# A change to a kernel

A Trainium2 kernel in Tile. Each change is traced through the code before it is run; then its result is given, and at the end why.

## The reference

~~~python
import math
import jax, jax.numpy as jnp
from jax import lax
import numpy as np
D_MODEL = 1024
BATCH = 1
SEQ = 1024
DEPTH = 1
CHUNK = 64
Q_BLOCK = 128
GLA_HEADS = 4
GLA_DK = 128
GLA_DV = 256
GLA_LOWRANK = 16
GLA_GATE_TEMP = 16.0
MLA_HEADS = 8
MLA_Q_LORA = 384
MLA_KV_LORA = 256
MLA_NOPE = 128
MLA_ROPE = 64
MLA_V = 128
ROPE_THETA = 10000.0
D_FF = ((8 * D_MODEL // 3 + 255) // 256) * 256
NORM_EPS = 1e-6
IN_SPLITS = (
    GLA_HEADS * GLA_DK,
    GLA_HEADS * GLA_DK,
    GLA_HEADS * GLA_DV,
    GLA_HEADS * GLA_DV,
    GLA_LOWRANK,
    MLA_Q_LORA,
    MLA_KV_LORA,
    MLA_ROPE,
)
D_IN = sum(IN_SPLITS)
GLA_WIDTH = GLA_HEADS * GLA_DV
MLA_WIDTH = MLA_HEADS * MLA_V
kernel_name = "hybrid_gla_mla_gated_sandwich_block"
def rms_norm(x, g):
    xf = x.astype(jnp.float32)
    y = xf * lax.rsqrt(jnp.mean(xf * xf, axis=-1, keepdims=True) + NORM_EPS)
    return (y * g.astype(jnp.float32)).astype(x.dtype)
def rope_tables(positions):
    inv_freq = 1.0 / (ROPE_THETA ** (jnp.arange(0, MLA_ROPE, 2, dtype=jnp.float32) / MLA_ROPE))
    ang = positions.astype(jnp.float32)[..., None] * inv_freq
    return jnp.cos(ang), jnp.sin(ang)
def apply_rope(x, cos, sin):
    half = x.shape[-1] // 2
    x1 = x[..., :half].astype(jnp.float32)
    x2 = x[..., half:].astype(jnp.float32)
    out = jnp.concatenate([x1 * cos - x2 * sin, x2 * cos + x1 * sin], axis=-1)
    return out.astype(x.dtype)
def gla_branch(h_q, h_k, h_v, h_g, h_a, w_a2, b_a2, gla_norm):
    B, S, _ = h_q.shape
    n_chunks = S // CHUNK
    f32 = jnp.float32
    q = h_q.reshape(B, S, GLA_HEADS, GLA_DK).astype(f32) * (GLA_DK ** -0.5)
    k = h_k.reshape(B, S, GLA_HEADS, GLA_DK).astype(f32)
    v = h_v.reshape(B, S, GLA_HEADS, GLA_DV).astype(f32)
    log_a = jax.nn.log_sigmoid((h_a @ w_a2 + b_a2).astype(f32)) / GLA_GATE_TEMP
    log_a = log_a.reshape(B, S, GLA_HEADS, GLA_DK)
    def to_chunks(t):
        return t.reshape(B, n_chunks, CHUNK, GLA_HEADS, t.shape[-1]).transpose(1, 0, 3, 2, 4)
    q, k, v, log_a = to_chunks(q), to_chunks(k), to_chunks(v), to_chunks(log_a)
    b = jnp.cumsum(log_a, axis=3)
    b_end = b[:, :, :, -1:, :]
    k_dec = k * jnp.exp(b_end - b)
    chunk_decay = jnp.exp(b_end[:, :, :, 0, :])
    def step(state, inp):
        qc, kc, vc, dc = inp
        state = dc[..., None] * state + jnp.einsum('bhck,bhcv->bhkv', kc, vc)
        out = jnp.einsum('bhck,bhkv->bhcv', qc, state)
        return state, out
    state0 = jnp.zeros((B, GLA_HEADS, GLA_DK, GLA_DV), f32)
    _, o = lax.scan(step, state0, (q, k_dec, v, chunk_decay))
    o = o.transpose(1, 0, 3, 2, 4).reshape(B, S, GLA_HEADS, GLA_DV)
    o = rms_norm(o, gla_norm)
    g = h_g.reshape(B, S, GLA_HEADS, GLA_DV).astype(f32)
    o = o * jax.nn.silu(g)
    return o.reshape(B, S, GLA_WIDTH).astype(h_q.dtype)
def mla_branch(c_q, c_kv, k_pe, cos, sin, q_norm, w_uq, kv_norm, w_ukv):
    B, S, _ = c_q.shape
    q = (rms_norm(c_q, q_norm) @ w_uq).reshape(B, S, MLA_HEADS, MLA_NOPE + MLA_ROPE)
    q_nope = q[..., :MLA_NOPE]
    q_pe = apply_rope(q[..., MLA_NOPE:], cos[:, :, None, :], sin[:, :, None, :])
    kv = (rms_norm(c_kv, kv_norm) @ w_ukv).reshape(B, S, MLA_HEADS, MLA_NOPE + MLA_V)
    k_nope = kv[..., :MLA_NOPE]
    v = kv[..., MLA_NOPE:]
    k_pe = apply_rope(k_pe, cos, sin)
    scale = (MLA_NOPE + MLA_ROPE) ** -0.5
    n_blocks = S // Q_BLOCK
    def blocks(t):
        return t.reshape(B, n_blocks, Q_BLOCK, MLA_HEADS, t.shape[-1]).transpose(1, 0, 2, 3, 4)
    key_chunk = jnp.arange(S) // CHUNK
    def attend(args):
        qn_b, qp_b, blk = args
        s = (jnp.einsum('bqhd,bkhd->bhqk', qn_b, k_nope)
             + jnp.einsum('bqhr,bkr->bhqk', qp_b, k_pe)).astype(jnp.float32) * scale
        q_chunk = (blk * Q_BLOCK + jnp.arange(Q_BLOCK)) // CHUNK
        mask = key_chunk[None, :] <= q_chunk[:, None]
        s = jnp.where(mask[None, None], s, -jnp.inf)
        p = jax.nn.softmax(s, axis=-1).astype(v.dtype)
        return jnp.einsum('bhqk,bkhd->bqhd', p, v)
    o = lax.map(attend, (blocks(q_nope), blocks(q_pe), jnp.arange(n_blocks)))
    return o.transpose(1, 0, 2, 3, 4).reshape(B, S, MLA_WIDTH)
def setup_inputs(seed: int = 0) -> dict:
    key = jax.random.key(seed)
    ks = jax.random.split(key, 24)
    f32 = jnp.float32
    def w(k, shape, fan_in):
        return jax.random.normal(k, shape, f32) * (fan_in ** -0.5)
    def gain(k, dim):
        return 1.0 + 0.02 * jax.random.normal(k, (DEPTH, dim), f32)
    x = jax.random.normal(ks[0], (BATCH, SEQ, D_MODEL), f32)
    offsets = jax.random.randint(ks[1], (BATCH, 1), 0, 4096, dtype=jnp.int32)
    positions = offsets + jnp.arange(SEQ, dtype=jnp.int32)[None, :]
    return {
        "x": x,
        "positions": positions,
        "pre_mix_norm": gain(ks[2], D_MODEL),
        "w_in": w(ks[3], (DEPTH, D_MODEL, D_IN), D_MODEL),
        "w_a2": w(ks[4], (DEPTH, GLA_LOWRANK, GLA_HEADS * GLA_DK), GLA_LOWRANK),
        "b_a2": 0.1 * jax.random.normal(ks[5], (DEPTH, GLA_HEADS * GLA_DK), f32),
        "gla_norm": gain(ks[6], GLA_DV),
        "w_o_gla": w(ks[7], (DEPTH, GLA_WIDTH, D_MODEL), GLA_WIDTH),
        "q_norm": gain(ks[8], MLA_Q_LORA),
        "w_uq": w(ks[9], (DEPTH, MLA_Q_LORA, MLA_HEADS * (MLA_NOPE + MLA_ROPE)), MLA_Q_LORA),
        "kv_norm": gain(ks[10], MLA_KV_LORA),
        "w_ukv": w(ks[11], (DEPTH, MLA_KV_LORA, MLA_HEADS * (MLA_NOPE + MLA_V)), MLA_KV_LORA),
        "w_o_mla": w(ks[12], (DEPTH, MLA_WIDTH, D_MODEL), MLA_WIDTH),
        "w_gate": w(ks[13], (DEPTH, D_MODEL, 2 * D_MODEL), D_MODEL),
        "b_gate": 0.02 * jax.random.normal(ks[14], (DEPTH, 2 * D_MODEL), f32),
        "w_out": w(ks[15], (DEPTH, D_MODEL, D_MODEL), D_MODEL),
        "post_mix_norm": gain(ks[16], D_MODEL),
        "pre_ffn_norm": gain(ks[17], D_MODEL),
        "w_ffn_gate": w(ks[18], (DEPTH, D_MODEL, D_FF), D_MODEL),
        "w_ffn_up": w(ks[19], (DEPTH, D_MODEL, D_FF), D_MODEL),
        "w_ffn_down": w(ks[20], (DEPTH, D_FF, D_MODEL), D_FF),
        "post_ffn_norm": gain(ks[21], D_MODEL),
    }
def reference(x, positions, pre_mix_norm, w_in, w_a2, b_a2, gla_norm, w_o_gla,
              q_norm, w_uq, kv_norm, w_ukv, w_o_mla, w_gate, b_gate, w_out,
              post_mix_norm, pre_ffn_norm, w_ffn_gate, w_ffn_up, w_ffn_down,
              post_ffn_norm):
    cos, sin = rope_tables(positions)
    split_points = list(np.cumsum(IN_SPLITS)[:-1])
    for l in range(DEPTH):
        h = rms_norm(x, pre_mix_norm[l])
        proj = h @ w_in[l]
        h_q, h_k, h_v, h_g, h_a, c_q, c_kv, k_pe = jnp.split(proj, split_points, axis=-1)
        y_a = gla_branch(h_q, h_k, h_v, h_g, h_a, w_a2[l], b_a2[l], gla_norm[l]) @ w_o_gla[l]
        y_b = mla_branch(c_q, c_kv, k_pe, cos, sin, q_norm[l], w_uq[l], kv_norm[l], w_ukv[l]) @ w_o_mla[l]
        gates = jax.nn.sigmoid(h @ w_gate[l] + b_gate[l])
        g_a, g_b = jnp.split(gates, 2, axis=-1)
        mixed = (g_a * y_a + g_b * y_b) @ w_out[l]
        x = x + rms_norm(mixed, post_mix_norm[l])
        h = rms_norm(x, pre_ffn_norm[l])
        f = (jax.nn.silu(h @ w_ffn_gate[l]) * (h @ w_ffn_up[l])) @ w_ffn_down[l]
        x = x + rms_norm(f, post_ffn_norm[l])
    return x
_drawn_inputs = setup_inputs
def setup_inputs(seed=0):
    import zlib
    import numpy as np
    out = dict(_drawn_inputs(seed))
    spreads = {}
    factors = {'gla_norm': 27.216,
     'q_norm': 8.0,
     'kv_norm': 8.0,
     'b_gate': 8.0,
     'post_mix_norm': 3.474,
     'pre_ffn_norm': 3.449,
     'post_ffn_norm': 16.398,
     'b_a2': 3.849}
    for name, (base, spread) in spreads.items():
        noise = np.random.default_rng([zlib.crc32(name.encode()), seed]).standard_normal(out[name].shape)
        drawn = base * np.exp(spread * noise) if base else spread * noise
        out[name] = __import__('jax').numpy.asarray(drawn.astype(out[name].dtype))
    for name, factor in factors.items():
        out[name] = (out[name] * factor).astype(out[name].dtype)
    return out
~~~

## The kernel

This version passes the check below. Parts that the changes do not touch are left out, as marked.

~~~python
import math
from contextlib import ExitStack
import concourse.bass as bass
import concourse.tile as tile
from concourse import mybir
F32 = mybir.dt.float32
F32R = mybir.dt.float32r
I32 = mybir.dt.int32
AF = mybir.ActivationFunctionType
ALU = mybir.AluOpType
AX = mybir.AxisListType
PSUM = bass.MemoryType.PSUM
DRAM = bass.MemoryType.DRAM
P = 128
D = 1024
KD = D // P
S = 1024
NT = S // P
H2 = 512
HEADS_A = 4
DV = 256
HEADS_B = 8
CQ = 3
CKV = 2
NOPE = 128
ROPE = 64
DFF = 2816
KF = DFF // P
KH = KF // 2
EPS = 1e-6
MASKED = -3.0e38
INV_FREQ_BITS = [
# ... lines 33 to 37 left out
G_PRE, G_PM, G_PF, G_PO, G_Q, G_KV, G_GLA, G_BG, G_INV, G_ONE = 0, 8, 16, 24, 32, 35, 37, 39, 55, 56
G_N = 57
C_ID, C_ONES, C_REV, C_CH = 0, 128, 256, 384
C_N = 414
NU = 34
NH = 13
NRAW = 7
NW = 7
NPRE = 16
HPRE = 14
def body(tc, a, out):
    nc = tc.nc
    act, dve, pe, pool, dma = nc.scalar, nc.vector, nc.tensor, nc.gpsimd, nc.sync.dma_start
    ctx = ExitStack()
    cp = ctx.enter_context(tc.tile_pool(name="cp", bufs=1))
    sp = ctx.enter_context(tc.tile_pool(name="sp", bufs=1))
    pp = ctx.enter_context(tc.tile_pool(name="pp", bufs=1, space=PSUM))
    dp = ctx.enter_context(tc.tile_pool(name="dp", bufs=1, space=DRAM))
    cnt = [0]
    def nm(s):
        cnt[0] += 1
        return f"{s}_{cnt[0]}"
    def U(shape, dt=F32, name="u"):
        return sp.tile(shape, dt, tag="u", name=nm(name), bufs=NU)
    def Hf(name="h", dt=F32, shape=(P, H2)):
        return sp.tile(list(shape), dt, tag="h", name=nm(name), bufs=NH)
    def A(shape=(P, 2, H2), name="pA"):
        return pp.tile(list(shape), F32, tag="A", name=nm(name), bufs=2)
    def B(shape=(P, H2), name="pB"):
        return pp.tile(list(shape), F32, tag="B", name=nm(name), bufs=4)
    def A1(name):
        return A(name=name)[:, 0]
    def tiny(n, name="ty"):
        return sp.tile([P, n], F32, tag="tiny", name=nm(name), bufs=16)
    def mm(o, l, r, start, stop, skip=False):
        pe.matmul(o, l, r, start=start, stop=stop, skip_group_check=skip)
    def mm3(o, l, r, first, last, skip=False):
        mm(o, l[0], r[0], first, False, skip)
        mm(o, l[0], r[1], False, False, skip)
        mm(o, l[1], r[0], False, last, skip)
    def split(src, h, l):
        act.copy(h, src)
        dve.tensor_tensor(l, src, h.bitcast(F32), op=ALU.subtract)
    def wraw(src):
        n = src.shape[-1]
        raw = sp.tile([P, H2], F32, tag="raw", name=nm("raw"), bufs=NRAW)[:, :n]
        dma(raw, src)
        return raw
    def wop(src):
        n = src.shape[-1]
        h = sp.tile([P, H2], F32R, tag="wh", name=nm("wh"), bufs=NW)[:, :n]
        l = sp.tile([P, H2], F32R, tag="wl", name=nm("wl"), bufs=NW)[:, :n]
        split(src, h, l)
        return h, l
    def wload(src, n=P):
        res = []
        w = src.shape[-1]
        for c in range(0, w, H2):
            e = min(w, c + H2)
            h, l = wop(wraw(src[:, c:e]))
            for k in range((e - c) // n):
                res.append((h[:, k * n:(k + 1) * n], l[:, k * n:(k + 1) * n]))
        return res
    def cols(t, sl):
        return t[0][:, sl], t[1][:, sl]
    def proj(o, w, acts, sl):
        for kt, t in enumerate(acts):
            mm3(o, w[kt], cols(t, sl), kt == 0, kt == len(acts) - 1)
    HS = [slice(0, 512), slice(512, 1024)]
    ALL = slice(0, H2)
    def run(gen, n=1):
        if gen is not None:
            for _ in range(n):
                if next(gen, None) is None:
                    return
    def finish(gen):
        for _ in gen:
            pass
    bg = []
    def back(n=1):
        while bg and n > 0:
            if next(bg[0], None) is None:
                bg.pop(0)
            else:
                n -= 1
    cst = cp.tile([P, C_N], F32, name="cst")
    gn = cp.tile([P, G_N], F32, name="gn")
    tc.keep_in_program_order(act.preload_act_table_set("trig_and_small"))
    ident = cst[:, C_ID:C_ID + P]
    ones = cst[:, C_ONES:C_ONES + P]
    mhalf = cp.tile([P, 1], F32, name="mhalf")
    pool.memset(mhalf, -0.5)
    def g(c):
        return gn[:, c:c + 1]
    def rpow(dst, src, n):
        pool.tensor_tensor(dst, src, mhalf.broadcast_to([P, n]), op=ALU.pow)
    def norm(sq, dim, box, want_tok=None, ps=B):
        pst = ps(name="p_nrm1")
        sqs = sq if isinstance(sq, list) else [sq]
        for j in range(4):
            for i, s in enumerate(sqs):
                mm(pst[:, 2 * j:2 * j + 2], s[:, j * P:(j + 1) * P], ones[:, 0:2], i == 0, i == len(sqs) - 1)
        v = tiny(4)
        dve.tensor_scalar(v, pst[:, 0:8:2], 1.0 / dim, EPS, op0=ALU.mult, op1=ALU.add)
        r = tiny(4) if want_tok is None else want_tok
        rpow(r, v, 4)
        yield 1
        yield 1
        pb = ps(name="p_nrm2")
        for j in range(4):
            mm(pb[:, j * P:(j + 1) * P], r[:, j:j + 1].broadcast_to([P, P]), ident, True, True)
        rb = Hf("rb")
        act.copy(rb, pb)
        box.append(rb)
    csD = dp.tile([2, 32, 1024], F32, name="csD")
    cnD = dp.tile([5, P, 1024], F32, name="cnD")
    kpD = dp.tile([2, P, 1024], F32, name="kpD")
    crD = dp.tile([5, 2, P, H2], F32, name="crD")
    krD = dp.tile([64, 1024], F32, name="krD")
    oD = dp.tile([8, P, 1024], F32, name="oD")
    ogD = dp.tile([8, P, 1024], F32, name="ogD")
    gaD = dp.tile([8, P, 1024], F32, name="gaD")
    maD = dp.tile([8, P, H2], F32, name="maD")
    mgD = dp.tile([2, 8, P, H2], F32, name="mgD")
    gbD = dp.tile([8, P, 1024], F32, name="gbD")
    omD = dp.tile([8, P, 1024], F32, name="omD")
    x1D = dp.tile([2, 8, P, H2], F32, name="x1D")
    p1D = dp.tile([2, 16, P, H2], F32, name="p1D")
    hnD = dp.tile([8, P, 1024], F32, name="hnD")
    fD = dp.tile([7, KH, P, H2], F32, name="fD")
    sD = dp.tile([4, 4, P, KH * P], F32, name="sD")
    def rotary():
        R = lambda: Hf("rr", F32, (P, 256))
        pos = Hf("pos", I32, (P, 256))
        dma(pos, a["pos"])
        MAGIC = 1.5 * 2 ** 23
        TWO_PI = 2 * math.pi
        PI1 = math.floor(TWO_PI * 2 ** 12) / 2 ** 12
        PI2 = math.floor((TWO_PI - PI1) * 2 ** 28) / 2 ** 28
        PI3 = TWO_PI - PI1 - PI2
        def rnd(src, scale):
            t, o = R(), R()
            dve.tensor_scalar(t, src, scale, MAGIC, op0=ALU.mult, op1=ALU.add)
            dve.tensor_scalar(o, t, MAGIC, None, op0=ALU.subtract)
            return o
        def fma(n, c, add):
            o = R()
            dve.scalar_tensor_tensor(o, n, c, add, op0=ALU.mult, op1=ALU.add)
            return o
        def turns(m, step):
            c = (step / TWO_PI) % 1.0
            c = c - round(c)
            ch = round(c * 2 ** 12) / 2 ** 12
            f = R()
            dve.tensor_scalar(f, m, ch, None, op0=ALU.mult)
            r = rnd(f, 1.0)
            o = R()
            dve.tensor_tensor(o, f, r, op=ALU.subtract)
            return fma(m, c - ch, o)
        def wrap(v):
            n = rnd(v, 1.0 / TWO_PI)
            v = fma(n, -PI1, v)
            v = fma(n, -PI2, v)
            return fma(n, -PI3, v)
# ... lines 202 to 235 left out
    sq = U([P, 1024], name="sq")
# ... lines 237 to 246 left out
        for i, sl in enumerate(pieces):
# ... lines 248 to 265 left out
    rtok = cp.tile([P, NT], F32, name="rtok")
# ... lines 267 to 281 left out
        elif kt in (1, 3):
# ... lines 283 to 312 left out
    rev = cp.tile([P, P + 30], F32R, name="rev")
    act.copy(rev, cst[:, C_REV:C_REV + P + 30])
    dec = cp.tile([P, HEADS_A, 2 * NT], F32, name="dec")
# ... lines 316 to 353 left out
    def op4(srcs, name):
        res = []
        for s in srcs:
            hl = U([P, 2, H2], F32R, name)
            split(s, hl[:, 0], hl[:, 1])
            res.append((hl[:, 0], hl[:, 1]))
        return res
    def bprod(o, w, bop, first=True):
        h, l = w
        for k in range(4):
            ksl = slice(k * P, (k + 1) * P)
            mm3(o, (h[:, ksl], l[:, ksl]), bop[k], first and k == 0, k == 3, not first)
    def wino(ops, slot, groups, npre):
        kept = {}
        def prep(gi):
            wn, m0, m1, use = groups[gi]
            r = [[wraw(a[wn][m][:, i * H2:(i + 1) * H2]) for i in range(2)] for m in (m0, m1)]
# ... lines 371 to 384 left out
        def flush(depth):
            while len(pend) > depth:
                w, f = pend.pop(0)
                f(w)
        def task0(src, f):
            pend.append((wop(src), f))
            flush(2)
        def early1(gi):
            wn, m0, m1, use = groups[gi]
            r = [wraw(a[wn][m0][:, i * H2:(i + 1) * H2]) for i in range(2)]
# ... lines 395 to 397 left out
            def f1(w):
                st["x"] = B(name="p_pre")
                bprod(st["x"], w, ops["b11"])
                p1 = Hf("p1")
                act.copy(p1, st["x"])
                dma(p1D[slot, gi], p1)
            def f2(w):
                bprod(st["x"], w, ops["b21"], False)
                use(0, st["x"])
            task0(r[0], f1)
# ... lines 408 to 410 left out
        def full(gi, d, nxt, side):
            use = groups[gi][3]
            st = {}
            def banks():
                if gi % 2:
                    st["y"], st["z"], st["w"], st["x"] = [B(name="p_wb") for _ in range(4)]
                else:
                    q1, q2 = A(name="p_wa"), A(name="p_wa")
                    st["y"], st["z"], st["w"], st["x"] = q1[:, 0], q1[:, 1], q2[:, 0], q2[:, 1]
            def f1(w):
                banks()
                bprod(st["x"], w, ops["b11"])
                st["p1"] = Hf("p1")
                act.copy(st["p1"], st["x"])
            def f6(w):
                if gi < npre:
                    banks()
                    st["p1"] = kept.pop(gi)
                st["u2"], st["u3"] = Hf("u2"), Hf("u3")
                bprod(st["y"], w, ops["t2"])
                dve.tensor_tensor(st["u2"], st["y"], st["p1"], op=ALU.add)
            def f2(w):
                bprod(st["x"], w, ops["b21"], False)
                use(0, st["x"])
            def f7(w):
                bprod(st["y"], w, ops["t3"], False)
                dve.tensor_tensor(st["u3"], st["y"], st["p1"], op=ALU.add)
                if gi < npre:
                    c22()
            def f5(w):
                bprod(st["z"], w, ops["t1"])
                if gi >= npre:
                    c22()
            def c22():
                c = Hf("c22")
                dve.tensor_tensor(c, st["z"], st["u3"], op=ALU.add)
                use(3, c)
            def f4(w):
                bprod(st["w"], w, ops["t4"])
                dve.tensor_tensor(st["u3"], st["w"], st["u3"], op=ALU.add)
                use(2, st["u3"])
            def f3(w):
                bprod(st["z"], w, ops["b22"], False)
                dve.tensor_tensor(st["u2"], st["z"], st["u2"], op=ALU.add)
                use(1, st["u2"])
            res = None
            def task(src, f):
                task0(src, f)
                if gi % 2 == 0:
                    side(gi)
            if gi >= npre:
                task(d["a11"], f1)
            task(d["s2"], f6)
            if gi >= npre:
                task(d["a12"], f2)
            for n, f in ((("s3", f7), ("s1", f5)) if gi >= npre else (("s1", f5), ("s3", f7))):
                task(d[n], f)
            if nxt is not None:
                res = prep(nxt)
            task(d["a22"], f4)
            task(d["s4"], f3)
            return res
        def early():
            for gi in range(npre):
                yield from early1(gi)
            flush(0)
        def rest(side=lambda gi: None):
            d = prep(0)
            for gi in range(len(groups)):
                d = full(gi, d, gi + 1 if gi + 1 < len(groups) else None, side)
            flush(0)
        return early(), rest, lambda: flush(0)
    def t_ops(ops, b11, b12, b21, b22):
        t3 = Hf("t3")
        dve.tensor_tensor(t3, b22, b12, op=ALU.subtract)
        if len(ops["b22"]) < 4:
            ops["b22"] += op4([b22], "b22")
        yield 1
        dve.tensor_tensor(b12, b12, b11, op=ALU.subtract)
        dve.tensor_tensor(b22, b22, b12, op=ALU.subtract)
        ops["t2"] += op4([b22], "t2")
        ops["t3"] += op4([t3], "t3")
        ops["t1"] += op4([b12], "t1")
        dve.tensor_tensor(b21, b21, b22, op=ALU.subtract)
        ops["t4"] += op4([b21], "t4")
        yield 1
    def spilled_ops(ops, src):
        for p in range(4):
            blk = []
            for q, j in ((p, 0), (p, 1), (p + 4, 0), (p + 4, 1)):
                t = Hf("hb")
                dma(t, src[q][:, HS[j]])
                blk.append(t)
            yield 1
            yield from t_ops(ops, *blk)
    def load4(src):
        t = Hf("ld")
        dma(t, src)
        return op4([t], "ld")[0]
    def down_sums():
        for p in range(4):
            for c in range(0, KH * P, H2):
                e = min(KH * P, c + H2)
                a11, a12, a21, a22 = [wraw(a["wfd"][2 * p + i][:, k * KH * P + c:k * KH * P + e]) for i in range(2) for k in range(2)]
                yield 1
                dve.tensor_tensor(a22, a21, a22, op=ALU.add)
                dve.tensor_tensor(a21, a11, a21, op=ALU.subtract)
                dve.tensor_tensor(a11, a22, a11, op=ALU.subtract)
                dve.tensor_tensor(a12, a12, a11, op=ALU.subtract)
                for i, t in enumerate((a22, a11, a21, a12)):
                    dma(sD[i, p][:, c:e], t)
                yield 1
    def latent_norm(i):
        m0, n, gcol = ((0, CQ, G_Q), (CQ, CKV, G_KV))[i]
        for j in range(2):
            ts = []
            for m in range(m0, m0 + n):
                t = Hf("cl")
                dma(t, crD[m, j])
                ts.append(t)
            yield 1
            for k, t in enumerate(ts):
                act.activation(t, t, AF.Square)
                if k:
                    dve.tensor_tensor(ts[0], ts[0], t, op=ALU.add)
            yield 1
            box = []
            yield from norm(ts[0], n * P, box)
            ts = []
            for m in range(m0, m0 + n):
                t = Hf("cl")
                dma(t, crD[m, j])
                ts.append(t)
            yield 1
            for k, t in enumerate(ts):
                dve.scalar_tensor_tensor(t, t, g(gcol + k), box[0], op0=ALU.mult, op1=ALU.mult)
                dma(cnD[m0 + k][:, HS[j]], t)
            yield 1
# ... lines 549 to 560 left out
    def rot_tables():
        c = U([P, 1024], name="cos")
        s = U([P, 1024], name="sin")
        for q in range(4):
            dma(c[32 * q:32 * q + 32], csD[0])
            dma(s[32 * q:32 * q + 32], csD[1])
        act.mul(s[0:64], s[0:64], -1.0)
        return c, s
# ... lines 569 to 601 left out
    QS = P ** -0.5
    def gla_scan(hd, vh):
# ... lines 604 to 606 left out
        def kvp(t):
# ... lines 608 to 621 left out
            return sh, sl
        def out(t, sh, sl):
            if t % 2 == 0:
                o[t // 2] = B((P, 2, DV), "p_o")
# ... lines 626 to 665 left out
    def v_proj(hd, vh):
        wv = wload(a["wv"][hd], DV)
        for t4 in range(2):
            ps = A((P, 4, DV), "p_v")
            for tt in range(4):
                for kt in range(KD):
                    mm3(ps[:, tt], cols(hn[kt][t4], slice(tt * P, (tt + 1) * P)), wv[kt], kt == 0, kt == KD - 1)
                if tt == 3:
                    vh.append((U([P, 4, DV], F32R, "vh"), U([P, 4, DV], F32R, "vl")))
                    split(ps, *vh[t4])
                yield 1
    def q_evict(ps):
        pv = ps.rearrange("p a (t e c) -> p (a t) e c", t=4, e=2)
        for e in range(2):
            csl = slice(64 * e, 64 * e + 64)
            act.activation(qm[e][0][:, :, csl], pv[:, :, e], AF.Copy, scale=QS)
            dve.scalar_tensor_tensor(qm[e][1][:, :, csl], pv[:, :, e], QS, qm[e][0][:, :, csl].bitcast(F32), op0=ALU.mult, op1=ALU.subtract)
    hops = dict(b11=[t[0] for t in hn[:4]], b21=[t[0] for t in hn[4:]], b22=[t[1] for t in hn[4:]],
                t1=[], t2=[], t3=[], t4=[])
    def lat_use(m0, m1):
        def use(i, src):
            t = Hf("cr")
            act.copy(t, src)
            dma(crD[(m0, m1)[i // 2], i % 2], t)
        return use
    def gate_use(m0, m1):
        def use(i, src):
            m = (m0, m1)[i // 2]
            t = Hf("gate")
            act.activation(t, src, AF.Sigmoid, bias=g(G_BG + m))
            dma((gaD[m] if m < 8 else gbD[m - 8])[:, HS[i % 2]], t)
        return use
    def og_use(m0, m1):
        o = {}
        def load(i):
            o[i] = Hf("o")
            dma(o[i], oD[(m0, m1)[i // 2]][:, HS[i % 2]])
        def use(i, src):
            t = Hf("sg")
            act.activation(t, src, AF.Silu)
            t2 = o.pop(i)
            dve.tensor_tensor(t, t, t2, op=ALU.mult)
            dma(ogD[(m0, m1)[i // 2]][:, HS[i % 2]], t)
# ... lines 709 to 716 left out
    for _ in v_proj(0, vs[0]):
        run(dgen)
    for _ in range(4):
        run(hpre)
        run(dgen)
    finish(dgen)
    hflush()
    ggen = spilled_ops(hops, hnD)
    sums = down_sums()
    for hd in range(HEADS_A):
        if hd:
            w = wload(a["wq"][hd])
            ps = A(name="p_q")
            for j in range(2):
                proj(ps[:, j], w, [t[j] for t in hn], ALL)
                finish(sgen)
                back()
            q_evict(ps)
        for e in range(2):
            rsl = slice(64 * e, 64 * e + 64)
            for t2 in range(4):
                tsl = slice(2 * t2, 2 * t2 + 2)
                split(kF[t2][rsl, :, hd * P:(hd + 1) * P], kdm[e][0][rsl, tsl], kdm[e][1][rsl, tsl])
        fill = v_proj(hd + 1, vs[hd + 1]) if hd + 1 < HEADS_A else hpre
        sgen = gla_scan(hd, vs[hd])
        for i in range(NT + 2):
            run(sgen)
            run(fill)
            if 2 <= i < 2 + 6:
                run(sums)
            if hd == HEADS_A - 1 and i >= 5:
                run(ggen)
        if hd + 1 < HEADS_A:
            finish(fill)
            back(2)
    back(100)
    for _ in hpre:
        finish(sgen)
        run(ggen)
    finish(ggen)
    lgen = [x for i in range(2) for x in [latent_norm(i)]]
    def side(gi):
        if gi >= 2:
            while lgen and next(lgen[0], None) is None:
                lgen.pop(0)
    hrest(side)
    for x in lgen:
        finish(x)
    def gla_out(j, ogs, use):
        for m in range(8):
            w = wload(a["wog"][m])
            ga = Hf("ga")
# ... lines 769 to 778 left out
    for i in range(5):
# ... lines 780 to 782 left out
        split(t, h, l)
        cn.append((h, l))
    kp = []
    for i in range(2):
        t = U([P, 1024], F32R, "kp")
        dma(t.bitcast(F32), kpD[i])
        kp.append(t)
    ct, st = rot_tables()
    SC = (NOPE + ROPE) ** -0.5
    qs, vv, qn, kn = {}, {}, {}, {}
    def pair_prep(pr):
        w = wload(a["wqp"][pr])
        q2 = [U([P, 1024], F32R, "qs") for _ in range(2)]
        for j in range(2):
# ... lines 797 to 803 left out
            ql = Hf("ql", F32R)
            act.copy(q2[0][:, HS[j]], r)
            dve.tensor_copy(q2[1][:, HS[j]], r)
            dve.tensor_tensor(ql, r, q2[0][:, HS[j]].bitcast(F32), op=ALU.subtract)
            for b in (0, 64):
                dma(q2[0][b + 32:b + 64, HS[j]].bitcast(F32), ql[b:b + 32].bitcast(F32))
                dma(q2[1][b:b + 32, HS[j]].bitcast(F32), ql[b + 32:b + 64].bitcast(F32))
            yield 1
        for hh in range(2):
            qs[2 * pr + hh] = q2[hh]
        yield from head_prep(2 * pr)
        w = wload(a["wv2"][pr], DV)
        v = [(U([P, 4, DV], F32R, "v2h"), U([P, 4, DV], F32R, "v2l")) for _ in range(2)]
# ... lines 817 to 826 left out
    def head_prep(hd):
        for name, d, c in (("wqn", qn, cn[:CQ]), ("wkn", kn, cn[CQ:])):
            w = wload(a[name][hd])
            t = (U([P, 1024], F32R, "qnh"), U([P, 1024], F32R, "qnl"))
            d[hd] = t
            for j in range(2):
                ps = B(name="p_" + name)
                proj(ps, w, c, HS[j])
                split(ps, t[0][:, HS[j]], t[1][:, HS[j]])
                yield 1
# ... lines 837 to 865 left out
        res = []
# ... lines 867 to 879 left out
    def av(hd, blk, ptt):
        po = B((P, 256), "p_av")
        for j in range(2 * blk + 2):
            th, tl = ptt[j // 2]
            vsl = slice((hd % 2) * P, (hd % 2) * P + P)
            v2 = vv[hd // 2][j // 4]
            mm3(po, (v2[0][:, j % 4, vsl], v2[1][:, j % 4, vsl]), (th[:, j % 2], tl[:, j % 2]), j == 0, j == 2 * blk + 1)
        bsl = slice(blk * 256, blk * 256 + 256)
        omf = Hf("omf", F32, (P, 256))
        act.copy(omf, po)
        dma(omD[hd][:, bsl], omf)
    finish(pair_prep(0))
    def prep_all():
        yield from head_prep(1)
        for pr in range(1, HEADS_B // 2):
            yield from pair_prep(pr)
            yield from head_prep(2 * pr + 1)
# ... lines 897 to 903 left out
    gen = prep_all()
# ... lines 905 to 927 left out
    def merge_ops():
        ptt = pt(pend[1], pend[2])
        yield 1
        av(pend[0], pend[1], ptt)
        yield 1
        yield from spilled_ops(mops, omD)
    mgen = merge_ops()
    def half0_ops():
        for n, k0 in (("b11", 0), ("b21", 4)):
            for kt in range(k0, k0 + 4):
                mops[n].append(load4(omD[kt][:, HS[0]]))
                if kt % 2:
                    yield 1
    h0gen = half0_ops()
    for i, _ in enumerate(gout):
# ... lines 943 to 947 left out
        def use(i, src):
            m, j = (m0, m1)[i // 2], i % 2
            gb = Hf("gb")
            dma(gb, gbD[m][:, HS[j]])
            if j == 0:
                ma = Hf("ma")
                dma(ma, maD[m])
            dve.tensor_tensor(gb, src, gb, op=ALU.mult)
            if j == 0:
                dve.tensor_tensor(gb, gb, ma, op=ALU.add)
            dma(mgD[j, m], gb)
        return use
    early, rest, _ = wino(mops, 0, [("wom", m, m + 1, merge_use(m, m + 1)) for m in range(0, 8, 2)], 4)
    for _ in early:
        run(mgen)
    finish(mgen)
    rest()
    def half_out(j, wname, acts, sl, nk, filler=None, mid=None):
        raw = [U([P, 2, H2], name="raw") for _ in range(4)]
        sq = Hf("sq")
# ... lines 968 to 987 left out
    def load_x(j):
        t = [U([P, 2, H2], name="xr") for _ in range(4)]
        for m in range(8):
            dma(t[m // 2][:, m % 2], a["xT"][m][:, HS[j]])
        return [t[m // 2][:, m % 2] for m in range(8)]
    def pre_ffn(j, raw, sq, xr):
        yield 1
        yield 1
        box = []
# ... lines 997 to 999 left out
        for m in range(8):
# ... lines 1001 to 1003 left out
            if m == 0:
                act.activation(sq2, raw[m], AF.Square)
            else:
                t = Hf()
                act.activation(t, raw[m], AF.Square)
                dve.tensor_tensor(sq2, sq2, t, op=ALU.add)
            yield 1
        yield 1
        box = []
        yield from norm([sq2], D, box)
        rb = box[0]
        for m in range(8):
            dve.scalar_tensor_tensor(raw[m], raw[m], g(G_PF + m), rb, op0=ALU.mult, op1=ALU.mult)
            if m % 2:
                yield 1
    x0 = load_x(0)
    mp = [load4(mgD[0, m]) for m in range(8)]
    ogs = []
    r0, s0 = half_out(0, "wout", mp, ALL, KD, lambda m: ogs.append(load4(ogD[m][:, HS[1]])))
    b11, b21 = [], []
    def chain0():
        yield from pre_ffn(0, r0, s0, x0)
        for k in range(4):
            b11.extend(op4([r0[k]], "b11"))
        yield 1
        for k in range(4):
            b21.extend(op4([r0[4 + k]], "b21"))
        yield 1
    c0 = chain0()
    mp = []
    def merge1(m, ga):
        t = Hf("mg")
        dma(t, mgD[1, m])
        dve.tensor_tensor(ga, ga, t, op=ALU.add)
        mp.extend(op4([ga], "mp"))
    for i, _ in enumerate(gla_out(1, ogs, merge1)):
        if i % 2:
            run(c0)
    r1, s1 = half_out(1, "wout", mp, ALL, KD, None, c0)
    finish(c0)
    x1 = load_x(1)
    fops = dict(b11=b11, b21=b21, b22=[], t1=[], t2=[], t3=[], t4=[])
    def ffn_ops():
        yield from pre_ffn(1, r1, s1, x1)
        for p in range(4):
            yield from t_ops(fops, r0[p], r1[p], r0[p + 4], r1[p + 4])
    fgen = ffn_ops()
    sg = {}
    def gate_of(mp_):
        def use(i, src):
            t = Hf("sg")
            act.activation(t, src, AF.Silu)
            sg[mp_, i] = t
        return use
    def up_of(mp_, pre):
        f = {}
        def load(i):
            if i == 1 and pre:
                f[0] = Hf("f11")
                dma(f[0], fD[0, mp_])
        def use(i, src):
            t = sg.pop((mp_, i))
            dve.tensor_tensor(t, src, t, op=ALU.mult)
            if i != 1:
                dma(fD[(0, 0, 1, 6)[i], mp_], t)
            if i or not pre:
                f[i] = t
            if i == 1:
                b11, b12, b21, b22 = [f.pop(k) for k in range(4)]
                ta, tb = U([P, 2, H2], name="ta"), U([P, 2, H2], name="tb")
                dve.tensor_tensor(ta[:, 0], b22, b12, op=ALU.subtract)
                dve.tensor_tensor(ta[:, 1], b12, b11, op=ALU.subtract)
                dve.tensor_tensor(tb[:, 0], b22, ta[:, 1], op=ALU.subtract)
                dve.tensor_tensor(tb[:, 1], b21, tb[:, 0], op=ALU.subtract)
                for k, o in ((3, ta[:, 0]), (5, ta[:, 1]), (2, tb[:, 0]), (4, tb[:, 1])):
                    dma(fD[k, mp_], o)
        use.load = load
        return use
    fgroups = []
    for mp_ in range(KH):
        fgroups.append(("wfg", mp_, mp_ + KH, gate_of(mp_)))
        fgroups.append(("wfu", mp_, mp_ + KH, up_of(mp_, 2 * mp_ + 1 < NPRE)))
    early, rest, _ = wino(fops, 1, fgroups, NPRE)
    for _ in early:
        run(fgen)
    finish(fgen)
    rest()
    H4 = H2 // 2
    QS4 = [slice(0, H4), slice(H4, H2)]
    def last_norm(j, raw, sq):
        box = []
        yield 1
        yield from norm(sq, D, box, ps=A1)
        rb = box[0]
        for m in range(8):
            xr = Hf("xr")
            dma(xr, x1D[j, m])
            dve.scalar_tensor_tensor(raw[m], raw[m], g(G_PO + m), rb, op0=ALU.mult, op1=ALU.mult)
            dve.tensor_tensor(raw[m], raw[m], xr, op=ALU.add)
            dma(out[m][:, HS[j]], raw[m])
            yield 1
    def load_set(n, res):
        for k in range(KH):
            res.append(load4(fD[n, k]))
            yield 1
    def weights(n, p):
        if n in (0, 1):
            return a["wfd"][2 * p][:, n * KH * P:(n + 1) * KH * P]
        if n == 4:
            return a["wfd"][2 * p + 1][:, KH * P:]
        return sD[{2: 1, 3: 2, 5: 0, 6: 3}[n], p]
    def prod(n, p, o, first, gens, sl=ALL):
        src = weights(n, p)
        for k0 in range(0, KH, 4):
            k1 = min(KH, k0 + 4)
            w = wload(src[:, k0 * P:k1 * P])
            for k in range(k0, k1):
                mm3(o[:, sl], w[k - k0], cols(ops[k], sl), first and k == 0, k == KH - 1, not first)
            for x in gens:
                run(x)
    def halves():
        t = [U([P, 2, H2], name="raw") for _ in range(2)]
        return [t[p // 2][:, p % 2] for p in range(4)]
    def square(box, src, sl=ALL):
        if not box:
            box.append(Hf("sq"))
            act.activation(box[0][:, sl], src, AF.Square)
        else:
            t = Hf("t")
            act.activation(t[:, sl], src, AF.Square)
            dve.tensor_tensor(box[0][:, sl], box[0][:, sl], t[:, sl], op=ALU.add)
    nxt = []
    finish(load_set(0, nxt))
    raw0, raw1, sq0, sq1 = [None] * 8, [None] * 8, [], []
    ln0 = None
    for n in range(7):
        ops, nxt = nxt, []
        loader = load_set(n + 1, nxt) if n < 6 else iter(())
        if n in (0, 4):
            bank = [A(name="p_wfd") for _ in range(2)]
            bank = [bank[p // 2][:, p % 2] for p in range(4)]
        elif n in (2, 5):
            bank = [B(name="p_wfd") for _ in range(4)]
        if n in (0, 1, 2, 3, 4):
            dst = halves()
        if n == 0:
            p1 = dst
        elif n == 2:
            u2 = dst
        elif n == 3:
            u3 = dst
        for p in range(4 if n < 6 else 2):
            prod(n, p, bank[p], n in (0, 2, 4, 5), (loader, ln0))
            if n == 0:
                act.copy(p1[p], bank[p])
            elif n == 1:
                square(sq0, bank[p])
                act.copy(dst[p], bank[p])
                raw0[2 * p] = dst[p]
            elif n in (2, 3):
                dve.tensor_tensor(dst[p], bank[p], p1[p], op=ALU.add)
            elif n == 4:
                dve.tensor_tensor(dst[p], bank[p], u3[p], op=ALU.add)
                raw0[2 * p + 1] = dst[p]
                square(sq0, dst[p])
            elif n == 5:
                dve.tensor_tensor(u3[p], bank[p], u3[p], op=ALU.add)
                raw1[2 * p + 1] = u3[p]
                square(sq1, u3[p])
            else:
                dve.tensor_tensor(u2[p], bank[p], u2[p], op=ALU.add)
                raw1[2 * p] = u2[p]
                square(sq1, u2[p])
        finish(loader)
        if n == 4:
            ln0 = last_norm(0, raw0, sq0)
    finish(ln0)
    sq1 = sq1[0]
    def finish4(q, sl, t):
        xr = [Hf("xr") for _ in range(4)]
        xr = [xr[m // 2][:, (m % 2) * H4:(m % 2) * H4 + H4] for m in range(8)]
        for m in range(8):
            dma(xr[m], x1D[1, m][:, sl])
        yield 1
        pst = A1("p_nrm1")
        for j in range(2):
            jsl = slice(sl.start + j * P, sl.start + j * P + P)
            mm(pst[:, 2 * j:2 * j + 2], sq1[:, jsl], ones[:, 0:2], True, False)
            mm(pst[:, 2 * j:2 * j + 2], t[:, jsl], ones[:, 0:2], False, True)
        v, r = tiny(2), tiny(2)
        dve.tensor_scalar(v, pst[:, 0:4:2], 1.0 / D, EPS, op0=ALU.mult, op1=ALU.add)
        rpow(r, v, 2)
        yield 1
        yield 1
        pb = A1("p_nrm2")[:, :H4]
        for j in range(2):
            mm(pb[:, j * P:(j + 1) * P], r[:, j:j + 1].broadcast_to([P, P]), ident, True, True)
        for m in range(8):
            d = raw1[m][:, sl]
            dve.scalar_tensor_tensor(d, d, g(G_PO + m), pb, op0=ALU.mult, op1=ALU.mult)
            (pool if m % 3 == 0 else dve).tensor_tensor(d, d, xr[m], op=ALU.add)
            dma(out[m][:, H2 + sl.start:H2 + sl.stop], d)
            if m % 2:
                yield 1
    def last(p, q, gen):
        sl = QS4[q]
        prod(6, p, bank[p], False, (gen,), sl)
        dve.tensor_tensor(u2[p][:, sl], bank[p][:, sl], u2[p][:, sl], op=ALU.add)
        raw1[2 * p] = u2[p]
        t = Hf("t")
        act.activation(t[:, sl], u2[p][:, sl], AF.Square)
        if p < 3:
            dve.tensor_tensor(sq1[:, sl], sq1[:, sl], t[:, sl], op=ALU.add)
        return t
    gen = None
    for q in range(2):
        last(2, q, gen)
        t = last(3, q, gen)
        if gen is not None:
            finish(gen)
        gen = finish4(q, QS4[q], t)
    finish(gen)
    ctx.close()
def _blocks(w, cols=128):
    import numpy as np
    k, m = w.shape
    return np.ascontiguousarray(w.reshape(k // 128, 128, m // cols, cols).transpose(2, 1, 0, 3).reshape(m // cols, 128, (k // 128) * cols))
def layout(inputs):
    import numpy as np
    f = {k: np.asarray(v) for k, v in inputs.items()}
    o = {}
# ... lines 1235 to 1264 left out
    o["wfu"] = _blocks(f["w_ffn_up"][0])
    o["wfd"] = _blocks(f["w_ffn_down"][0])
    gn = np.zeros((128, G_N), np.float32)
    for c, n in ((G_PRE, "pre_mix_norm"), (G_PM, "post_mix_norm"), (G_PF, "pre_ffn_norm"), (G_PO, "post_ffn_norm"),
# ... lines 1269 to 1271 left out
    gn[:, G_INV] = np.tile(np.array(INV_FREQ_BITS, np.uint32).view(np.float32), 4)
# ... lines 1273 to 1282 left out
def kernel(**inputs):
    import numpy as np
    import concourse.bacc as bacc
    from concourse.bass_utils import run_bass_kernel_spmd
    nc = bacc.Bacc("TRN2", target_bir_lowering=False, num_devices=1)
    arrays, aps = {}, {}
    for name, t in layout(inputs).items():
        arrays[f"in_{name}_dram"] = t
        aps[name] = nc.dram_tensor(f"in_{name}_dram", t.shape, mybir.dt.from_np(t.dtype), kind="ExternalInput").ap()
    out = nc.dram_tensor("out_0_dram", (8, 128, 1024), F32, kind="ExternalOutput").ap()
# ... lines 1293 to 1298 left out
~~~

## The check

Each version is built for the chip and then run in the instruction-level simulator with its race detector on. The run must end, and the outputs must be finite and agree with the reference within bounds. A version can fail by a data race, a semaphore race, a deadlock, NaN or inf, wrong values, a read of memory that it has not written, or a refusal by the build. The simulator fills memory that was never written with NaN and refuses most reads of bytes that still belong to an earlier tile. Tile gives a tile its slot at its first write; tiles of one tag take their slots in the order in which the code first writes them, while other ready work may be reordered; a deadlock over slots is found when the kernel is built.

## Change 1, to the kernel above

~~~diff
--- before.py
+++ after.py
@@ -65,8 +65,6 @@
         return pp.tile(list(shape), F32, tag="A", name=nm(name), bufs=2)
     def B(shape=(P, H2), name="pB"):
         return pp.tile(list(shape), F32, tag="B", name=nm(name), bufs=4)
-    def A1(name):
-        return A(name=name)[:, 0]
     def tiny(n, name="ty"):
         return sp.tile([P, n], F32, tag="tiny", name=nm(name), bufs=16)
     def mm(o, l, r, start, stop, skip=False):
@@ -131,8 +129,8 @@
         return gn[:, c:c + 1]
     def rpow(dst, src, n):
         pool.tensor_tensor(dst, src, mhalf.broadcast_to([P, n]), op=ALU.pow)
-    def norm(sq, dim, box, want_tok=None, ps=B):
-        pst = ps(name="p_nrm1")
+    def norm(sq, dim, box, want_tok=None):
+        pst = B(name="p_nrm1")
         sqs = sq if isinstance(sq, list) else [sq]
         for j in range(4):
             for i, s in enumerate(sqs):
@@ -143,7 +141,7 @@
         rpow(r, v, 4)
         yield 1
         yield 1
-        pb = ps(name="p_nrm2")
+        pb = B(name="p_nrm2")
         for j in range(4):
             mm(pb[:, j * P:(j + 1) * P], r[:, j:j + 1].broadcast_to([P, P]), ident, True, True)
         rb = Hf("rb")
@@ -164,7 +162,7 @@
     x1D = dp.tile([2, 8, P, H2], F32, name="x1D")
     p1D = dp.tile([2, 16, P, H2], F32, name="p1D")
     hnD = dp.tile([8, P, 1024], F32, name="hnD")
-    fD = dp.tile([7, KH, P, H2], F32, name="fD")
+    fD = dp.tile([8, KH, P, H2], F32, name="fD")
     sD = dp.tile([4, 4, P, KH * P], F32, name="sD")
     def rotary():
         R = lambda: Hf("rr", F32, (P, 256))
@@ -456,8 +454,7 @@
             res = None
             def task(src, f):
                 task0(src, f)
-                if gi % 2 == 0:
-                    side(gi)
+                side(gi)
             if gi >= npre:
                 task(d["a11"], f1)
             task(d["s2"], f6)
@@ -742,7 +739,7 @@
         for i in range(NT + 2):
             run(sgen)
             run(fill)
-            if 2 <= i < 2 + 6:
+            if 1 <= i < 7:
                 run(sums)
             if hd == HEADS_A - 1 and i >= 5:
                 run(ggen)
@@ -756,7 +753,7 @@
     finish(ggen)
     lgen = [x for i in range(2) for x in [latent_norm(i)]]
     def side(gi):
-        if gi >= 2:
+        if gi >= 2 and gi % 2 == 0:
             while lgen and next(lgen[0], None) is None:
                 lgen.pop(0)
     hrest(side)
@@ -1059,23 +1056,23 @@
         f = {}
         def load(i):
             if i == 1 and pre:
-                f[0] = Hf("f11")
-                dma(f[0], fD[0, mp_])
+                f[0] = Hf("f12")
+                dma(f[0], fD[7, mp_])
         def use(i, src):
             t = sg.pop((mp_, i))
             dve.tensor_tensor(t, src, t, op=ALU.mult)
-            if i != 1:
-                dma(fD[(0, 0, 1, 6)[i], mp_], t)
+            if i or pre:
+                dma(fD[(7, 0, 5, 6)[i], mp_], t)
             if i or not pre:
                 f[i] = t
             if i == 1:
-                b11, b12, b21, b22 = [f.pop(k) for k in range(4)]
+                b12, b11, b22, b21 = [f.pop(k) for k in range(4)]
                 ta, tb = U([P, 2, H2], name="ta"), U([P, 2, H2], name="tb")
-                dve.tensor_tensor(ta[:, 0], b22, b12, op=ALU.subtract)
                 dve.tensor_tensor(ta[:, 1], b12, b11, op=ALU.subtract)
                 dve.tensor_tensor(tb[:, 0], b22, ta[:, 1], op=ALU.subtract)
+                dve.tensor_tensor(ta[:, 0], b22, b12, op=ALU.subtract)
                 dve.tensor_tensor(tb[:, 1], b21, tb[:, 0], op=ALU.subtract)
-                for k, o in ((3, ta[:, 0]), (5, ta[:, 1]), (2, tb[:, 0]), (4, tb[:, 1])):
+                for k, o in ((1, tb[:, 0]), (2, ta[:, 0]), (3, tb[:, 1]), (4, ta[:, 1])):
                     dma(fD[k, mp_], o)
         use.load = load
         return use
@@ -1083,17 +1080,29 @@
     for mp_ in range(KH):
         fgroups.append(("wfg", mp_, mp_ + KH, gate_of(mp_)))
         fgroups.append(("wfu", mp_, mp_ + KH, up_of(mp_, 2 * mp_ + 1 < NPRE)))
+    def load_set(n, res):
+        for k in range(KH):
+            res.append(load4(fD[n, k]))
+            yield 1
     early, rest, _ = wino(fops, 1, fgroups, NPRE)
     for _ in early:
         run(fgen)
     finish(fgen)
-    rest()
+    nxt = []
+    loader = load_set(0, nxt)
+    cnt_side = [0]
+    def side(gi):
+        if gi == KF - 1:
+            cnt_side[0] += 1
+            if cnt_side[0] > 4:
+                run(loader, 3)
+    rest(side)
     H4 = H2 // 2
     QS4 = [slice(0, H4), slice(H4, H2)]
     def last_norm(j, raw, sq):
         box = []
         yield 1
-        yield from norm(sq, D, box, ps=A1)
+        yield from norm(sq, D, box)
         rb = box[0]
         for m in range(8):
             xr = Hf("xr")
@@ -1102,16 +1111,13 @@
             dve.tensor_tensor(raw[m], raw[m], xr, op=ALU.add)
             dma(out[m][:, HS[j]], raw[m])
             yield 1
-    def load_set(n, res):
-        for k in range(KH):
-            res.append(load4(fD[n, k]))
-            yield 1
     def weights(n, p):
-        if n in (0, 1):
-            return a["wfd"][2 * p][:, n * KH * P:(n + 1) * KH * P]
-        if n == 4:
+        if n in (0, 6):
+            k = n // 6
+            return a["wfd"][2 * p][:, k * KH * P:(k + 1) * KH * P]
+        if n == 3:
             return a["wfd"][2 * p + 1][:, KH * P:]
-        return sD[{2: 1, 3: 2, 5: 0, 6: 3}[n], p]
+        return sD[{1: 1, 2: 2, 4: 0, 5: 3}[n], p]
     def prod(n, p, o, first, gens, sl=ALL):
         src = weights(n, p)
         for k0 in range(0, KH, 4):
@@ -1132,52 +1138,53 @@
             t = Hf("t")
             act.activation(t[:, sl], src, AF.Square)
             dve.tensor_tensor(box[0][:, sl], box[0][:, sl], t[:, sl], op=ALU.add)
-    nxt = []
-    finish(load_set(0, nxt))
     raw0, raw1, sq0, sq1 = [None] * 8, [None] * 8, [], []
     ln0 = None
+    finish(loader)
     for n in range(7):
         ops, nxt = nxt, []
         loader = load_set(n + 1, nxt) if n < 6 else iter(())
-        if n in (0, 4):
-            bank = [A(name="p_wfd") for _ in range(2)]
-            bank = [bank[p // 2][:, p % 2] for p in range(4)]
-        elif n in (2, 5):
-            bank = [B(name="p_wfd") for _ in range(4)]
-        if n in (0, 1, 2, 3, 4):
+        if n == 0:
+            xb = [A(name="p_wfd") for _ in range(2)]
+            xb = [xb[p // 2][:, p % 2] for p in range(4)]
+        elif n in (1, 3, 4):
+            yb = [B(name="p_wfd") for _ in range(4)]
+        bank = xb if n in (0, 6) else yb
+        if n in (0, 1, 2, 3, 6):
             dst = halves()
         if n == 0:
             p1 = dst
+        elif n == 1:
+            u2 = dst
         elif n == 2:
-            u2 = dst
-        elif n == 3:
             u3 = dst
+        elif n == 6:
+            c11 = dst
         for p in range(4 if n < 6 else 2):
-            prod(n, p, bank[p], n in (0, 2, 4, 5), (loader, ln0))
+            prod(n, p, bank[p], n in (0, 1, 3, 4), (loader, ln0))
             if n == 0:
                 act.copy(p1[p], bank[p])
-            elif n == 1:
-                square(sq0, bank[p])
-                act.copy(dst[p], bank[p])
-                raw0[2 * p] = dst[p]
-            elif n in (2, 3):
+            elif n in (1, 2):
                 dve.tensor_tensor(dst[p], bank[p], p1[p], op=ALU.add)
+            elif n == 3:
+                dve.tensor_tensor(dst[p], bank[p], u3[p], op=ALU.add)
+                raw1[2 * p + 1] = dst[p]
+                square(sq1, dst[p])
             elif n == 4:
-                dve.tensor_tensor(dst[p], bank[p], u3[p], op=ALU.add)
-                raw0[2 * p + 1] = dst[p]
-                square(sq0, dst[p])
+                dve.tensor_tensor(u3[p], bank[p], u3[p], op=ALU.add)
+                raw0[2 * p + 1] = u3[p]
+                square(sq0, u3[p])
             elif n == 5:
-                dve.tensor_tensor(u3[p], bank[p], u3[p], op=ALU.add)
-                raw1[2 * p + 1] = u3[p]
-                square(sq1, u3[p])
+                dve.tensor_tensor(u2[p], bank[p], u2[p], op=ALU.add)
+                raw0[2 * p] = u2[p]
+                square(sq0, u2[p])
             else:
-                dve.tensor_tensor(u2[p], bank[p], u2[p], op=ALU.add)
-                raw1[2 * p] = u2[p]
-                square(sq1, u2[p])
+                square(sq1, bank[p])
+                act.copy(c11[p], bank[p])
+                raw1[2 * p] = c11[p]
         finish(loader)
-        if n == 4:
+        if n == 5:
             ln0 = last_norm(0, raw0, sq0)
-    finish(ln0)
     sq1 = sq1[0]
     def finish4(q, sl, t):
         xr = [Hf("xr") for _ in range(4)]
@@ -1185,7 +1192,7 @@
         for m in range(8):
             dma(xr[m], x1D[1, m][:, sl])
         yield 1
-        pst = A1("p_nrm1")
+        pst = B(name="p_nrm1")
         for j in range(2):
             jsl = slice(sl.start + j * P, sl.start + j * P + P)
             mm(pst[:, 2 * j:2 * j + 2], sq1[:, jsl], ones[:, 0:2], True, False)
@@ -1195,7 +1202,7 @@
         rpow(r, v, 2)
         yield 1
         yield 1
-        pb = A1("p_nrm2")[:, :H4]
+        pb = B(name="p_nrm2")[:, :H4]
         for j in range(2):
             mm(pb[:, j * P:(j + 1) * P], r[:, j:j + 1].broadcast_to([P, P]), ident, True, True)
         for m in range(8):
@@ -1205,23 +1212,24 @@
             dma(out[m][:, H2 + sl.start:H2 + sl.stop], d)
             if m % 2:
                 yield 1
-    def last(p, q, gen):
+    def last(p, q, gens):
         sl = QS4[q]
-        prod(6, p, bank[p], False, (gen,), sl)
-        dve.tensor_tensor(u2[p][:, sl], bank[p][:, sl], u2[p][:, sl], op=ALU.add)
-        raw1[2 * p] = u2[p]
+        prod(6, p, xb[p], False, gens, sl)
         t = Hf("t")
-        act.activation(t[:, sl], u2[p][:, sl], AF.Square)
+        act.activation(t[:, sl], xb[p][:, sl], AF.Square)
+        act.copy(c11[p][:, sl], xb[p][:, sl])
+        raw1[2 * p] = c11[p]
         if p < 3:
             dve.tensor_tensor(sq1[:, sl], sq1[:, sl], t[:, sl], op=ALU.add)
         return t
     gen = None
     for q in range(2):
-        last(2, q, gen)
-        t = last(3, q, gen)
+        last(2, q, (ln0, gen))
+        t = last(3, q, (ln0, gen))
         if gen is not None:
             finish(gen)
         gen = finish4(q, QS4[q], t)
+        finish(ln0)
     finish(gen)
     ctx.close()
 def _blocks(w, cols=128):
~~~

### Trace

1. Hunks in order.
   - `A1` is dropped, and `norm` now always takes its two PSUM tiles from tag B.
   - `fD` grows from 7 to 8 sets (DRAM).
   - `side(gi)` is called after every task.
   - `sums` runs at i = 1..6 instead of 2..7.
   - The latent `side` gains its own parity test.
   - `up_of` renames its four blocks and renumbers the `fD` sets.
   - `load_set` moves up, and a counting `side` preloads set 0 in group 21.
   - `weights`, the seven-product loop, its banks (`xb` on A, `yb` on B) and its destinations are reordered.
   - `finish4` uses B, and `last` works on `xb` and `c11` and also drives `ln0`.

2. Who passes `ps` or calls `A1`? The printed callers were `last_norm` and `finish4`, both changed. The PSUM total stays 2×2 + 4 = 8 banks. Parts of half_out and pre_ffn are left out; nothing is presumed from them.

3. Is the latent `side` still called at the same points? Before, it ran for even gi and acted when gi >= 2. Now it runs for every gi and acts when gi >= 2 and even. The set is identical. The default lambda for other `rest()` calls does nothing.

4. `down_sums` has 4 p × 3 chunks (0:512, 512:1024, 1024:1408) × 2 yields = 24 yields. Four heads × 6 calls = 24, and the last call executes the final `dma(sD[i, p]...)` before its yield. Does the shift strand raw slots? The pairs are now (1,2), (3,4), (5,6), so four raw tiles are held from an odd i to the next even i. `v_proj` has wload at its first step (i = 0), each raw tile being consumed by its own `wop`. In head 3, `early1` holds the two tiles of `r`. 4 + 2 = 6 of NRAW = 7, and every release lies earlier in code order than the next group's need. At a head's end none is held, so `wload(a["wq"])` finds slots. The middle of early1 is left out, but its `r` is only two tiles.

5. The algebra of `up_of`. `use` gets i = 0,1,2,3 for F11, F12, F21, F22. The line `b12, b11, b22, b21 = [f.pop(k) ...]` gives b12=F11, b11=F12, b22=F21, b21=F22, which is a swap of the column halves. Then ta1 = b12−b11 = T1, tb0 = b22−T1 = T2, ta0 = b22−b12 = T3, tb1 = b21−T2 = T4.
   - Stores: fD[1]=T2, fD[2]=T3, fD[3]=T4, fD[4]=T1.
   - From (7,0,5,6): fD[0]=F12=b11, fD[5]=F21=b22, fD[6]=F22=b21.
   - fD[7]=F11 only when `pre`.

6. Is fD[7, mp_] written before `load` reads it? `pre` is 2·mp_+1 < 16, the same groups for which early1's f2 calls `use(0, ...)`. `if i or pre` stores i = 0 there. `load` reads the same index, and this set is separate from fD[0], which is now written by i = 1. For mp_ = 8..10, f[0] is kept in SBUF and nothing reads fD[7]. The call site of `load` is left out (wino); its index and condition are unchanged. All k of sets 0 to 6 are filled by i = 1, 2, 3.

7. Products. sD[0]=S1, sD[1]=S2, sD[2]=S3, sD[3]=S4 from the printed in-place sums.
   - n=0: a11·b11 → p1 in `xb`.
   - n=1: S2·T2 + p1 = u2.
   - n=2: the same `yb` gains S3·T3, + p1 = u3.
   - n=3: a22·T4 in a new `yb`, + u3 = C21, column half 1 after the swap, stored in raw1[2p+1].
   - n=4: S1·T1 + u3 = C22 → raw0[2p+1].
   - n=5: S4·b22 added, + u2 = C12 → raw0[2p].
   - n=6: a12·b21 added to `xb` = C11 → raw1[2p].
   
   This matches `full`'s u2/u3 formulas. `weights` with k = 6//6 = 1 takes columns 1408:2816, which is a12. The n=3 destination is separate, so u3 survives for n=4.

8. Do `xb`'s partial sums survive from n=0 to n=6? The start flags are n in (0,1,3,4), so n=6 starts with False and the has_written bits must still be set. The Trainium skill's page on PSUM says that a first matmul clears the whole bank and quadrants, and that reads by ScalarE or VectorE leave the bits alone. `xb` is two A tiles of two banks each, one bank per p. Both A slots stay live until `last`, and after the change no tile of tag A is made in between. The norm tiles went to B for this reason. In `last`, q=0 adds columns 0:256 and q=1 adds 256:512, all without start, on bits set by n=0. The sums are kept.

9. B slots: `yb` takes all four at n=1, again at n=3 (after n=2's reads), and again at n=4. `last_norm` is created only after n=5, whose reads free the four slots. Its pst and pb, and `finish4`'s pairs, then share the four slots, one pair at a time. Group 21 is odd and used B, whose reads precede n=1. No cycle forms.

10. The preload. len(fgroups) = 22 = KF, so `gi == KF - 1` is group 21, which has 7 tasks. The count exceeds 4 at tasks 5, 6, 7, giving 9 steps, k = 0..8. Is fD[0,8] stored? Its group is 17, and with a queue of depth 2 it is flushed during group 18. k = 9 and 10 load in `finish(loader)` after `flush(0)`, when group 21's `use(1)` has issued its stores. `loader` is looked up late, but `side` is not called after its reassignment.

11. U slots (34) during the preload. The fops hold 7×4 = 28. Could 28 + 9 = 37 deadlock? At task 5 the flush has already executed f1, f6, f2 of group 21, the last readers of b11, t2 and b21, so 12 are released by earlier code. Live, at most: 16 + 9 loads + ta/tb + group 21's own sa/sb = 29. It fits. H slots: 4 sg/f tiles, p1, u2, u3, c22 = 8, and each `ld` is released by its own split; 13 suffice.

12. U slots in the product loop: ops 11 + nxt 11 + p1, u2, u3 (6) at n=2 = 28, and at n=3 28 with the new destination. At n=6, 11 + u2, u3, n=3's tiles and c11 (8) = 19. All are under 34.

13. Tail. `sq1` has four squares from n=3, two at n=6 and p=2 in `last`, while p=3 comes through `t` in `finish4`: eight. `sq0` has four at n=4 and four at n=5. `ln0` is None until n=5 ends, and `run(None)` returns. It needs about 12 calls, gets 6 at n=6 and 6 in q=0, and then `finish(ln0)` runs it out. raw1[4] and raw1[6] are set before `finish4(0)` first runs in q=1, and only the columns of `sl` are read. H live there, at most: sq1, t, four xr, next t, and `ln0`'s sq0, rb and one xr: under 13.

14. Engine legality: ACT reads fp32 PSUM in `xb` and writes SBUF. Pool's add in `finish4` works on `d` and `xr[m]`, both SBUF. DVE's one PSUM input is pb, as the single-input rule requires.

15. Weighing: no fault found. The riskiest new access is n=6's accumulation into `xb` with start False across five other products. It is closed by the two A slots being held and by `norm` now drawing from B. The second is the early load of set 0, closed by k ≤ 8 and by the freed b11, t2, b21 tiles. The forecast is a pass, with small residual doubt from the left-out parts of wino.

Verdict before the run: it passes the check (chance of passing: 90 in 100).

### Result

The version passed the check.

## Why change 1 passed

A near version gave wrong values:

~~~text
output 0 (1, 1024, 1024): relative error 8.588e-01 (under 2e-2 is asked for); farthest at (0, 111, 550): 46.418983459472656 for -57.38258361816406
~~~

From that version to this one:

~~~diff
--- before.py
+++ after.py
@@ -740,5 +740,5 @@
             run(sgen)
             run(fill)
-            if 2 <= i < 2 + 6:
+            if 1 <= i < 7:
                 run(sums)
             if hd == HEADS_A - 1 and i >= 5:
@@ -1095,6 +1095,6 @@
         if gi == KF - 1:
             cnt_side[0] += 1
-            if cnt_side[0] > 3:
-                run(loader, 2)
+            if cnt_side[0] > 4:
+                run(loader, 3)
     rest(side)
     H4 = H2 // 2
@@ -1144,5 +1144,5 @@
     for n in range(7):
         ops, nxt = nxt, []
-        loader = load_set((1, 2, 3, 4, 6, 5)[n], nxt) if n < 6 else iter(())
+        loader = load_set(n + 1, nxt) if n < 6 else iter(())
         if n == 0:
             xb = [A(name="p_wfd") for _ in range(2)]
~~~

The easiest place to break was the pairing of factor sets with weights after the renumbering. The change writes F21 (the swapped b22) to `fD[5]` and F22 (b21) to `fD[6]` through `fD[(7, 0, 5, 6)[i], mp_]`. Product 5 takes `sD[3]` (S4) and needs b22; product 6 takes the a12 columns of `wfd` and needs b21. `loader = load_set(n + 1, nxt)` hands set 5 to product 5 and set 6 to product 6.

The near version read `(1, 2, 3, 4, 6, 5)[n]`, so S4 met b21 and a12 met b22. Every value stayed finite, but `raw0[2 * p]` and `raw1[2 * p]` were wrong, and through `sq0` and `sq1` the norms of both halves as well. The message fits: token 111 lies in half 0, and feature 550 lies in block 4, which is `raw0[2 * p]` with p = 2.

The other two differences move only when work is issued: the preload takes 4 × 2 = 8 steps there against 3 × 3 = 9 here, and `finish(loader)` completes either. No run isolates the three differences. The deciding rule is the product identity in the code.

The partial sums in `xb` hold because both A tiles keep their slots until `last`, no matmul with start touches their banks after n=0, and ScalarE or VectorE accesses leave the written bits alone (the Trainium skill, PSUM).

On a chip. No chip run of this version is shown, and a pass in the simulator leaves that open.

The trace in hindsight. The forecast was right. Steps 5 and 7 decided it: they fix which block each `fD` set holds and which weights meet it, exactly the pairing that the near version broke. They did not quote the loader line that joins the two, though they used its order.

Recounted: 24 `sums` yields against 4 × 6 calls; 7 tasks and 9 preload steps; at most 28 − 12 + 9 + 2 + 2 = 29 U tiles; 28 at n=2 and n=3, 19 at n=6; 12 calls for `ln0`, 6 + 6.

Step 6 rested on the left-out call site of `load`, and step 4 on the partly left-out `early1`. The pass settles, for the simulator, the doubts over slot deadlock and over the unseen parts of `wino`.

To carry over. When intermediate sets are renumbered and a product loop is reordered, write one row per product with the block stored, the set index loaded and the weight block used, and check each row against the algebra. Also check that, while an accumulator held across other products keeps its PSUM slot, the other tiles of its tag still find slots enough.
